# Interleaving the reduction tail of the adaLN modulation generators with the FFN and output-projection matmuls

A Trainium2 kernel in Tile, reviewed for correctness before it was run.

## The reference

~~~python
import math
import jax, jax.numpy as jnp
from jax import lax
import numpy as np
D_MODEL = 1024
BATCH = 1
SEQ = 512
DEPTH = 2
CHUNK = 64
Q_BLOCK = 128
D_MIX = D_MODEL
SSD_WIDTH = D_MIX // 2
SSD_HEAD_DIM = 64
SSD_HEADS = SSD_WIDTH // SSD_HEAD_DIM
SSD_GROUPS = 2
SSD_HPG = SSD_HEADS // SSD_GROUPS
SSD_STATE = 128
SSD_CONV = 4
SSD_CONV_DIM = SSD_WIDTH + 2 * SSD_GROUPS * SSD_STATE
SSD_IN = SSD_WIDTH + SSD_CONV_DIM + SSD_HEADS
FOX_WIDTH = D_MIX // 4
FOX_HEAD_DIM = 64
FOX_HEADS = FOX_WIDTH // FOX_HEAD_DIM
FOX_IN = 3 * FOX_WIDTH + FOX_HEADS
SCONV_WIDTH = D_MIX - SSD_WIDTH - FOX_WIDTH
SCONV_K = 3
SCONV_IN = 3 * SCONV_WIDTH
D_IN_PROJ = SSD_IN + FOX_IN + SCONV_IN
D_FF = 2816
ALPHA = (2 * DEPTH) ** 0.25
BETA = (8 * DEPTH) ** -0.25
LN_EPS = 1e-5
RMS_EPS = 1e-5
N_SUB = 3
kernel_name = "hybrid_ssd_fox_shortconv_macaron_deepnorm_adaln"
def layer_norm(x, g, b):
    xf = x.astype(jnp.float32)
    mu = jnp.mean(xf, axis=-1, keepdims=True)
    var = jnp.mean(jnp.square(xf - mu), axis=-1, keepdims=True)
    return ((xf - mu) * lax.rsqrt(var + LN_EPS) * g + b).astype(x.dtype)
def causal_depthwise_conv(x, w, b=None):
    k_w, ch = w.shape
    y = lax.conv_general_dilated(
        x, w[:, None, :], window_strides=(1,), padding=[(k_w - 1, 0)],
        dimension_numbers=("NWC", "WIO", "NWC"), feature_group_count=ch)
    return y if b is None else y + b
def swiglu_ffn(h, w_in, w_out):
    gate, up = jnp.split(h @ w_in, 2, axis=-1)
    return (jax.nn.silu(gate) * up) @ w_out
def segsum(a):
    t = a.shape[-1]
    cs = jnp.cumsum(a, axis=-1)
    diff = cs[..., :, None] - cs[..., None, :]
    mask = jnp.tril(jnp.ones((t, t), dtype=bool))
    return jnp.where(mask, diff, -jnp.inf)
def ssd_chunked_scan(xdt, a, bm, cm):
    b, seq, g, e, p = xdt.shape
    n = bm.shape[-1]
    nc = seq // CHUNK
    xdt = xdt.reshape(b, nc, CHUNK, g, e, p)
    bm = bm.reshape(b, nc, CHUNK, g, n)
    cm = cm.reshape(b, nc, CHUNK, g, n)
    a = jnp.transpose(a.reshape(b, nc, CHUNK, g, e), (0, 3, 4, 1, 2))
    a_cs = jnp.cumsum(a, axis=-1)
    l_mat = jnp.exp(segsum(a))
    cb = jnp.einsum("bclgn,bcsgn->bgcls", cm, bm)
    y_diag = jnp.einsum("bgcls,bgecls,bcsgep->bclgep", cb, l_mat, xdt)
    decay_states = jnp.exp(a_cs[..., -1:] - a_cs)
    states = jnp.einsum("bclgn,bgecl,bclgep->bcgepn", bm, decay_states, xdt)
    chunk_a = jnp.pad(a_cs[..., -1], ((0, 0), (0, 0), (0, 0), (1, 0)))
    decay_chunk = jnp.exp(segsum(chunk_a))
    states = jnp.concatenate([jnp.zeros_like(states[:, :1]), states], axis=1)
    states_in = jnp.einsum("bgezc,bcgepn->bzgepn", decay_chunk, states)[:, :-1]
    y_off = jnp.einsum("bclgn,bcgepn,bgecl->bclgep", cm, states_in, jnp.exp(a_cs))
    return (y_diag + y_off).reshape(b, seq, g, e, p)
def mamba2_group(proj, conv_w, conv_b, dt_bias, a_log, d_skip, norm_g):
    b, seq, _ = proj.shape
    z, xbc, dt_raw = jnp.split(proj, [SSD_WIDTH, SSD_WIDTH + SSD_CONV_DIM], axis=-1)
    xbc = jax.nn.silu(causal_depthwise_conv(xbc, conv_w, conv_b))
    xs, bm, cm = jnp.split(xbc, [SSD_WIDTH, SSD_WIDTH + SSD_GROUPS * SSD_STATE], axis=-1)
    xs = xs.astype(jnp.float32).reshape(b, seq, SSD_GROUPS, SSD_HPG, SSD_HEAD_DIM)
    bm = bm.astype(jnp.float32).reshape(b, seq, SSD_GROUPS, SSD_STATE)
    cm = cm.astype(jnp.float32).reshape(b, seq, SSD_GROUPS, SSD_STATE)
    dt = jax.nn.softplus(dt_raw.astype(jnp.float32) + dt_bias.astype(jnp.float32))
    dt = dt.reshape(b, seq, SSD_GROUPS, SSD_HPG)
    a_head = -jnp.exp(a_log.astype(jnp.float32)).reshape(SSD_GROUPS, SSD_HPG)
    y = ssd_chunked_scan(xs * dt[..., None], dt * a_head, bm, cm)
    y = y + d_skip.astype(jnp.float32).reshape(SSD_GROUPS, SSD_HPG)[:, :, None] * xs
    y = y.reshape(b, seq, SSD_WIDTH) * jax.nn.silu(z.astype(jnp.float32))
    yg = y.reshape(b, seq, SSD_GROUPS, SSD_WIDTH // SSD_GROUPS)
    yg = yg * lax.rsqrt(jnp.mean(jnp.square(yg), axis=-1, keepdims=True) + RMS_EPS)
    return (yg.reshape(b, seq, SSD_WIDTH) * norm_g).astype(proj.dtype)
def fox_group(proj, f_bias):
    b, seq, _ = proj.shape
    q, k, v, f = jnp.split(proj, [FOX_WIDTH, 2 * FOX_WIDTH, 3 * FOX_WIDTH], axis=-1)
    q = q.reshape(b, seq, FOX_HEADS, FOX_HEAD_DIM)
    k = k.reshape(b, seq, FOX_HEADS, FOX_HEAD_DIM)
    v = v.reshape(b, seq, FOX_HEADS, FOX_HEAD_DIM)
    log_f = jax.nn.log_sigmoid(f.astype(jnp.float32) + f_bias.astype(jnp.float32))
    cum_f = jnp.transpose(jnp.cumsum(log_f, axis=1), (0, 2, 1))
    scale = FOX_HEAD_DIM ** -0.5
    outs = []
    for i in range(seq // Q_BLOCK):
        q0, end = i * Q_BLOCK, (i + 1) * Q_BLOCK
        s = jnp.einsum("bqhd,bkhd->bhqk", q[:, q0:end], k[:, :end]).astype(jnp.float32) * scale
        s = s + cum_f[:, :, q0:end, None] - cum_f[:, :, None, :end]
        mask = jnp.arange(q0, end)[:, None] >= jnp.arange(end)[None, :]
        prob = jax.nn.softmax(jnp.where(mask, s, -jnp.inf), axis=-1)
        outs.append(jnp.einsum("bhqk,bkhd->bqhd", prob.astype(v.dtype), v[:, :end]))
    return jnp.concatenate(outs, axis=1).reshape(b, seq, FOX_WIDTH)
def shortconv_group(proj, conv_w):
    bg, cg, xin = jnp.split(proj, 3, axis=-1)
    return bg * causal_depthwise_conv(cg * xin, conv_w)
def modulate(x, shift, scale):
    return x * (1.0 + scale) + shift
def setup_inputs(seed: int = 0) -> dict:
    key = jax.random.key(seed)
    ks = jax.random.split(key, 24)
    def nrm(k, shape, s):
        return jax.random.normal(k, shape, jnp.float32) * s
    dt0 = jnp.exp(jax.random.uniform(ks[12], (DEPTH, SSD_HEADS), jnp.float32,
                                     minval=math.log(1e-3), maxval=math.log(1e-1)))
    return {
        "x": nrm(ks[0], (BATCH, SEQ, D_MODEL), 1.0),
        "c": nrm(ks[1], (BATCH, D_MODEL), 1.0),
        "ln_in_g": 1.0 + nrm(ks[2], (D_MODEL,), 0.01),
        "ln_in_b": nrm(ks[3], (D_MODEL,), 0.01),
        "ada_w": nrm(ks[4], (DEPTH, D_MODEL, N_SUB * 3 * D_MODEL), 0.5 * D_MODEL ** -0.5),
        "ada_b": nrm(ks[5], (DEPTH, N_SUB * 3 * D_MODEL), 0.01),
        "ffn1_w_in": nrm(ks[6], (DEPTH, D_MODEL, 2 * D_FF), D_MODEL ** -0.5),
        "ffn1_w_out": nrm(ks[7], (DEPTH, D_FF, D_MODEL), BETA * D_FF ** -0.5),
        "mix_w_in": nrm(ks[8], (DEPTH, D_MODEL, D_IN_PROJ), D_MODEL ** -0.5),
        "mix_w_out": nrm(ks[9], (DEPTH, D_MIX, D_MODEL), BETA * D_MIX ** -0.5),
        "ssd_conv_w": nrm(ks[10], (DEPTH, SSD_CONV, SSD_CONV_DIM), SSD_CONV ** -0.5),
        "ssd_conv_b": nrm(ks[11], (DEPTH, SSD_CONV_DIM), 0.01),
        "ssd_dt_bias": dt0 + jnp.log(-jnp.expm1(-dt0)),
        "ssd_a_log": jnp.log(jax.random.uniform(ks[13], (DEPTH, SSD_HEADS), jnp.float32,
                                                 minval=1.0, maxval=16.0)),
        "ssd_d": 1.0 + nrm(ks[14], (DEPTH, SSD_HEADS), 0.01),
        "ssd_norm_g": 1.0 + nrm(ks[15], (DEPTH, SSD_WIDTH), 0.01),
        "fox_f_bias": jax.random.uniform(ks[16], (DEPTH, FOX_HEADS), jnp.float32,
                                         minval=1.0, maxval=5.0),
        "sconv_w": nrm(ks[17], (DEPTH, SCONV_K, SCONV_WIDTH), SCONV_K ** -0.5),
        "ffn2_w_in": nrm(ks[18], (DEPTH, D_MODEL, 2 * D_FF), D_MODEL ** -0.5),
        "ffn2_w_out": nrm(ks[19], (DEPTH, D_FF, D_MODEL), BETA * D_FF ** -0.5),
        "ln_g": 1.0 + nrm(ks[20], (DEPTH, N_SUB, D_MODEL), 0.01),
        "ln_b": nrm(ks[21], (DEPTH, N_SUB, D_MODEL), 0.01),
    }
def reference(x, c, ln_in_g, ln_in_b, ada_w, ada_b, ffn1_w_in, ffn1_w_out,
              mix_w_in, mix_w_out, ssd_conv_w, ssd_conv_b, ssd_dt_bias, ssd_a_log,
              ssd_d, ssd_norm_g, fox_f_bias, sconv_w, ffn2_w_in, ffn2_w_out,
              ln_g, ln_b):
    b = x.shape[0]
    x = layer_norm(x, ln_in_g, ln_in_b)
    c_act = jax.nn.silu(c)
    for l in range(DEPTH):
        mod = (c_act @ ada_w[l] + ada_b[l]).reshape(b, N_SUB, 3, 1, D_MODEL)
        h = modulate(x, mod[:, 0, 0], mod[:, 0, 1])
        y = swiglu_ffn(h, ffn1_w_in[l], ffn1_w_out[l])
        x = layer_norm(ALPHA * x + 0.5 * mod[:, 0, 2] * y, ln_g[l, 0], ln_b[l, 0])
        h = modulate(x, mod[:, 1, 0], mod[:, 1, 1])
        proj = h @ mix_w_in[l]
        p_ssd, p_fox, p_sc = jnp.split(proj, [SSD_IN, SSD_IN + FOX_IN], axis=-1)
        y_ssd = mamba2_group(p_ssd, ssd_conv_w[l], ssd_conv_b[l], ssd_dt_bias[l],
                             ssd_a_log[l], ssd_d[l], ssd_norm_g[l])
        y_fox = fox_group(p_fox, fox_f_bias[l])
        y_sc = shortconv_group(p_sc, sconv_w[l])
        y = jnp.concatenate([y_ssd, y_fox, y_sc], axis=-1) @ mix_w_out[l]
        x = layer_norm(ALPHA * x + mod[:, 1, 2] * y, ln_g[l, 1], ln_b[l, 1])
        h = modulate(x, mod[:, 2, 0], mod[:, 2, 1])
        y = swiglu_ffn(h, ffn2_w_in[l], ffn2_w_out[l])
        x = layer_norm(ALPHA * x + 0.5 * mod[:, 2, 2] * y, ln_g[l, 2], ln_b[l, 2])
    return x
_first_inputs = setup_inputs
def setup_inputs(seed=0):
    import zlib
    import numpy as np
    out = dict(_first_inputs(seed))
    spreads = {}
    factors = {'ln_in_g': 22.481,
     'ln_in_b': 24.184,
     'ada_b': 8.0,
     'ssd_conv_b': 8.0,
     'ssd_a_log': 7.722,
     'ssd_d': 50.471,
     'ssd_norm_g': 52.766,
     'fox_f_bias': 22.672}
    for name, (base, spread) in spreads.items():
        noise = np.random.default_rng([zlib.crc32(name.encode()), seed]).standard_normal(out[name].shape)
        drawn = base * np.exp(spread * noise) if base else spread * noise
        out[name] = __import__('jax').numpy.asarray(drawn.astype(out[name].dtype))
    for name, factor in factors.items():
        out[name] = (out[name] * factor).astype(out[name].dtype)
    return out
_narrow_inputs = setup_inputs
def setup_inputs(seed=0):
    out = dict(_narrow_inputs(seed))
    wider = {'ssd_dt_bias': 4.27,
     'ssd_a_log': 12.0,
     'ssd_d': 3.34,
     'ssd_norm_g': 3.77,
     'fox_f_bias': 12.0}
    for name, times in wider.items():
        mean = out[name].mean()
        out[name] = (mean + times * (out[name] - mean)).astype(out[name].dtype)
    return out
_drawn_inputs = setup_inputs
def setup_inputs(seed=0):
    import zlib
    import numpy as np
    out = dict(_drawn_inputs(seed))
    spreads = {}
    factors = {}
    for name, (base, spread) in spreads.items():
        noise = np.random.default_rng([zlib.crc32(name.encode()), seed]).standard_normal(out[name].shape)
        drawn = base * np.exp(spread * noise) if base else spread * noise
        out[name] = __import__('jax').numpy.asarray(drawn.astype(out[name].dtype))
    for name, factor in factors.items():
        out[name] = (out[name] * factor).astype(out[name].dtype)
    return out
~~~

## The kernel before

This version passed the check below.

Parts that the change does not touch are left out, as marked.

~~~python
from contextlib import ExitStack
import concourse.bass as bass
import concourse.tile as tile
from concourse import mybir
from concourse._compat import with_exitstack
from concourse.masks import make_identity
F32 = mybir.dt.float32
F32R = mybir.dt.float32r
BF16 = mybir.dt.bfloat16
AF = mybir.ActivationFunctionType
ALU = mybir.AluOpType
AX = mybir.AxisListType
P = 128
D = 1024
T = 512
NT = T // P
KD = D // P
DFF = 2816
NPAIR = DFF // 256
DEPTH = 2
ALPHA = (2 * DEPTH) ** 0.25
LN_EPS = 1e-5
RMS_EPS = 1e-5
NEG = -1.0e30
NLONG = 28
NTMP = 9
NW = 6
PAD_W = 16
POS = 1
BPOS = 2
TICK = object()
CR = (2.7, 1.3)
WSZ = 1024
C_Z, C_XS, C_B, C_C, C_DT = 0, 512, 1024, 1280, 1536
C_Q, C_K, C_V, C_F = 1544, 1800, 2056, 2312
C_SB, C_SC, C_SX = 2316, 2572, 2828
class InOrder:
    def __init__(self, tc, eng):
        self.tc, self.eng, self.prev, self.on = tc, eng, None, False
    def __getattr__(self, name):
        f = getattr(self.eng, name)
        def call(*a, **k):
            ins = f(*a, **k)
            if self.on:
                if self.prev is not None:
                    issue_after(self.tc, ins, self.prev)
                self.prev = ins
            return ins
        return call
def issue_after(tc, ins, prev):
    tc.add_manual_dep(ins.ins, prev.ins.name,
                      mybir.DependencyInfo(mybir.DependencyClass.NoSync, mybir.DependencyReason.DATA),
                      reason="issue order")
@with_exitstack
def trunk(ctx, tc, x, c, ln_in_g, ln_in_b, ada_w, ada_b, ffn1_w_in, ffn1_w_out,
          mix_w_in, mix_w_out, ssd_conv_w, ssd_conv_b, ssd_dt_bias, ssd_a_log,
          ssd_d, ssd_norm_g, fox_f_bias, sconv_w, ffn2_w_in, ffn2_w_out,
          ln_g, ln_b, out):
    nc = tc.nc
    pool, sp = nc.gpsimd, nc.sync
    pe, dve, act = (InOrder(tc, e) for e in (nc.tensor, nc.vector, nc.scalar))
    const = ctx.enter_context(tc.tile_pool(name="const", bufs=1))
    def shift(name, words):
        ctx.enter_context(tc.tile_pool(name=name, bufs=1)).tile([P, words], F32, name=name)
    shift("pad0", PAD_W)
    rawp = ctx.enter_context(tc.tile_pool(name="rawp", bufs=2))
    adap = ctx.enter_context(tc.tile_pool(name="adap", bufs=2))
    whp = ctx.enter_context(tc.tile_pool(name="whp", bufs=NW))
    wlp = ctx.enter_context(tc.tile_pool(name="wlp", bufs=NW))
    lp = ctx.enter_context(tc.tile_pool(name="lp", bufs=NLONG))
    tp = ctx.enter_context(tc.tile_pool(name="tp", bufs=NTMP))
    hp = ctx.enter_context(tc.tile_pool(name="hp", bufs=1))
    sm = ctx.enter_context(tc.tile_pool(name="sm", bufs=3))
    psa = ctx.enter_context(tc.tile_pool(name="psa", bufs=4, space=bass.MemoryType.PSUM))
    psb = ctx.enter_context(tc.tile_pool(name="psb", bufs=4, space=bass.MemoryType.PSUM))
    def pa(shape, name):
        return psa.tile(shape, F32, tag="a", name=name)
    def pb(shape, name):
        return psb.tile(shape, F32, tag="b", name=name)
    def slot(shape, dt, name):
        return lp.tile(shape, dt, tag="s", name=name)
    def tmp(shape, name, dt=F32):
        return tp.tile(shape, dt, tag="t", name=name)
    def mm3(ps, lh, ll, rh, rl, first, last):
        pe.matmul(ps, ll, rh, start=first, stop=False)
        pe.matmul(ps, lh, rl, start=False, stop=False)
        mm_last[0] = pe.matmul(ps, lh, rh, start=False, stop=last)
    mm_last = [None]
    def after(ins, prev):
        if prev is not None:
            issue_after(tc, ins, prev)
    ident = const.tile([P, P], F32, name="ident")
    make_identity(nc, ident)
    ones = const.tile([P, P], F32, name="ones")
    pool.memset(ones, 1.0)
    mhalf = const.tile([P, 2], F32, name="mhalf")
    pool.memset(mhalf, -0.5)
    cT = const.tile([P, KD], F32, name="cT")
    xt = [const.tile([P, D], F32, name=f"x{t}") for t in range(NT)]
    def load_x(t):
        sp.dma_start(xt[t], x[0, t * P:(t + 1) * P, :])
    R_CW, R_CB, R_SW, R_NG, NROW = 72, 104, 112, 118, 122
    vT = [const.tile([P, NROW], F32, name=f"vT{l}") for l in range(DEPTH)]
    lnT = const.tile([P, 96], F32, name="lnT")
    firstT = const.tile([P, 32], F32, name="firstT")
    def rows_v(l):
        rows = slot([NROW, P], F32, f"rows{l}")
        act.dma_start(rows[0:72, :], ada_b[l].rearrange("(r p) -> r p", p=P))
        act.dma_start(rows[R_CW:R_CB, :], ssd_conv_w[l].rearrange("k (c p) -> (k c) p", p=P))
        act.dma_start(rows[R_CB:R_SW, :], ssd_conv_b[l].rearrange("(c p) -> c p", p=P))
        act.dma_start(rows[R_SW:R_NG, :], sconv_w[l].rearrange("k (c p) -> (k c) p", p=P))
# ... lines 112 to 129 left out
    identb = const.tile([P, P], BF16, name="identb")
    onesr = const.tile([P, P], F32R, name="onesr")
    upper = const.tile([P, P], F32, name="upper")
    slowr = const.tile([P, P], F32R, name="slowr")
    slow = const.tile([P, P], F32, name="slow")
    qb = const.tile([P, 2, 2, P], F32R, name="qb")
    negmb = const.tile([P, P], BF16, name="negmb")
    sgn12 = const.tile([P, 12], F32, name="sgn12")
# ... lines 138 to 158 left out
    def small_loads(l):
        b = const.tile([P, 12], F32, name=f"bias12{l}")
        sp.dma_start(b[:, 0:4], fox_f_bias[l].partition_broadcast(P))
        sp.dma_start(b[:, 4:12], ssd_dt_bias[l].partition_broadcast(P))
        bias12.append(b)
        na = const.tile([P, 12], F32, name=f"na12{l}")
        sp.dma_start(na[:, 4:12], ssd_a_log[l].partition_broadcast(P))
        pool.memset(na[:, 0:4], -1.0)
        na12.append(na)
        d = const.tile([P, 8], F32, name=f"dbc{l}")
        sp.dma_start(d, ssd_d[l].partition_broadcast(P))
        dbc.append(d)
    def neg_a():
        for na in na12:
            e = act.activation(na[:, 4:12], na[:, 4:12], AF.Exp)
            after(e, act_last[0])
            act_last[0] = e
            dve.tensor_scalar(na[:, 4:12], na[:, 4:12], -1.0, None, op0=ALU.mult)
    gates = {}
    aff = {}
    modA = [None] * 7
    modB = [None] * 7
    ln_done = [None]
    def ada_acc(l, col):
        w = ada_w[l].rearrange("(p k) f -> p k f", k=KD)
        acc = [slot([P, 512], F32, f"acc{l}_{col}_{h}") for h in range(2)]
        for k in range(KD):
            raw = adap.tile([P, D], F32, tag="ra", name=f"ra{l}_{col}_{k}")
            sp.dma_start(raw, w[:, k, col:col + D])
            for h in range(2):
                rk = raw[:, h * 512:(h + 1) * 512]
                if k == 0:
                    after(dve.tensor_scalar(acc[h], rk, cT[:, 0:1], None, op0=ALU.mult), ln_done[0])
                else:
                    dve.scalar_tensor_tensor(acc[h], rk, cT[:, k:k + 1], acc[h],
                                             op0=ALU.mult, op1=ALU.add)
            yield acc
        yield TICK
        yield acc
    def acc_split(acc):
        parts = []
        los = adap.tile([P, 2, 512], F32R, tag="ra", name="gl")
        for h in range(2):
            hi, lo = tmp([P, 512], "gh", F32R), los[:, h]
            act.activation(hi, acc[h], AF.Copy)
            dve.tensor_tensor(lo, acc[h], hi.bitcast(F32), ALU.subtract)
            parts.append((hi, lo))
        return parts
    def acc_sum(ps, hi, lo):
        pe.matmul(ps, onesr, hi, start=True, stop=False)
        pe.matmul(ps, onesr, lo, start=False, stop=True)
    def new_mod(s):
        modA[s] = const.tile([P, KD], F32, name=f"modA{s}")
        modB[s] = const.tile([P, KD], F32, name=f"modB{s}")
    def mod_finish(s, a, b, psc, pss):
        l, j = divmod(s, 3)
        if s == 0:
            shift, scale, g, be = (firstT[:, r + a:r + b] for r in (0, 8, 16, 24))
        else:
            r = j * 24
            shift, scale = vT[l][:, r + a:r + b], vT[l][:, r + 8 + a:r + 8 + b]
            r = 8 * (s - 1)
            g, be = lnT[:, r + a:r + b], lnT[:, 48 + r + a:48 + r + b]
        sc, sh = modA[s][:, a:b], modB[s][:, a:b]
        mt = sm.tile([P, KD], F32, tag="mtmp", name="mtmp", bufs=2)[:, a:b]
        dve.scalar_tensor_tensor(sc, psc, 1.0, scale, op0=ALU.add, op1=ALU.add)
        dve.tensor_tensor(sh, pss, shift, ALU.add)
        dve.tensor_tensor(mt, sc, be, ALU.mult)
        dve.tensor_tensor(sh, sh, mt, ALU.add)
        dve.tensor_tensor(sc, sc, g, ALU.mult)
    def ada_ss(s):
        l, j = divmod(s, 3)
        new_mod(s)
        pres = []
        for which in (1, 0):
            acc = None
            for a in ada_acc(l, (j * 3 + which) * D):
                acc = acc if a is TICK else a
                yield a
            sums = sm.tile([P, KD], F32, tag=f"sums{which}", name=f"sums{which}", bufs=1)
            parts = acc_split(acc)
            yield TICK
            for h in range(2):
                ps = pb([P, 4, P], f"pm{s}_{which}_{h}")
                acc_sum(ps, *parts[h])
                dg = tmp([P, 4, P], "dg")
                dve.tensor_tensor(dg, ps, ident[:, None, :].to_broadcast([P, 4, P]), ALU.mult)
                dve.tensor_reduce(sums[:, h * 4:h * 4 + 4], dg, axis=AX.X, op=ALU.add)
            pres.append(sums)
        mod_finish(s, 0, KD, *pres)
    FIRST = ((0, 4), (4, 3), (7, 1))
    def ada_first(part, which):
        w = ada_w[0].rearrange("(p k) f -> p k f", k=KD)
        kk, nk = FIRST[part]
        n, nb = nk * P, (2, 1, 4)[part]
        c0 = which * D + kk * P
        raws = []
        for k in range(0, KD, nb):
            if part > 0:
                raw = slot([P, nb, n], F32, f"rf{part}_{which}_{k}")
            else:
                raw = (wlp, whp)[which].tile([P, nb, n], F32, tag=("wl", "wh")[which], name=f"rf{part}_{which}_{k}")
            sp.dma_start(raw, w[:, k:k + nb, c0:c0 + n])
            raws += [raw[:, i, :] for i in range(nb)]
        return raws
    def sum_first(part, raws):
        n = FIRST[part][1] * P
        acc = [None, None]
        for which in (1, 0):
            r = raws[(1 - which) * KD:(2 - which) * KD]
            a = acc[which] = tmp([P, n], f"af{part}_{which}")
            for k in range(KD):
                if k == 0:
                    dve.tensor_scalar(a, r[0], cT[:, 0:1], None, op0=ALU.mult)
                else:
                    dve.scalar_tensor_tensor(a, r[k], cT[:, k:k + 1], a, op0=ALU.mult, op1=ALU.add)
                yield acc
    def mod_first(part, acc):
        kk, nk = FIRST[part]
        ps = pb([P, 2, nk], f"pmf{part}")
        for which in (1, 0):
            for j in range(nk):
                pe.matmul(ps[:, which, j:j + 1], acc[which][:, j * P:(j + 1) * P], ones[:, 0:1],
                          start=True, stop=True)
        return lambda: mod_finish(0, kk, kk + nk, ps[:, 1], ps[:, 0])
    def ada_gate(s):
        l, j = divmod(s, 3)
        col = (j * 3 + 2) * D
        gate = [slot([P, 512], F32, f"gate{s}_{h}") for h in range(2)]
        for h in range(2):
            sp.dma_start(gate[h], ada_b[l, col + h * 512:col + h * 512 + 512].partition_broadcast(P))
        acc = None
        for a in ada_acc(l, col):
            acc = acc if a is TICK else a
            yield a
        parts = acc_split(acc)
        yield TICK
        for h in range(2):
            ps = pb([P, 512], f"pg{s}_{h}")
            acc_sum(ps, *parts[h])
            dve.tensor_tensor(gate[h], ps, gate[h], ALU.add)
        gates[s] = gate
    def ln_vectors(s):
        g, b = (ln_in_g, ln_in_b) if s == 0 else (ln_g[(s - 1) // 3, (s - 1) % 3], ln_b[(s - 1) // 3, (s - 1) % 3])
        for n, v in (("g", g), ("b", b)):
            for h in range(2):
                a = slot([P, 512], F32, f"ln{n}{s}_{h}")
                act.dma_start(a, v[h * 512:(h + 1) * 512].partition_broadcast(P))
                aff[s, n, h] = a
    pending = []
    credit = [0.0, 0.0]
    def begin(*gens):
        pending.extend(gens)
        credit[0] = 0.0
        credit[1] = len(pending) and CR[0] if len(gens) > 2 else CR[1]
    def tick():
        credit[0] += credit[1]
        while pending and credit[0] >= 1:
            try:
                if next(pending[0]) is TICK:
                    break
                credit[0] -= 1
            except StopIteration:
                pending.pop(0)
    def drain():
        while pending:
            try:
                next(pending[0])
            except StopIteration:
                pending.pop(0)
    def load(w, c0, r0, k, n, name):
        raw = rawp.tile([P, 2048], F32, tag="raw", name="r" + name)
        v = raw[:, :k * n].rearrange("p (k f) -> p k f", f=n)
        sp.dma_start(v, w[r0:r0 + k * P, c0:c0 + n].rearrange("(k p) f -> p k f", p=P))
        return v
    last = [None]
    def split(v, name, prev=None):
        a, b = v.shape[1], v.shape[2]
        wh = whp.tile([P, WSZ], F32R, tag="wh", name="h" + name)[:, :a * b].rearrange("p (a b) -> p a b", b=b)
        wl = wlp.tile([P, WSZ], F32R, tag="wl", name="l" + name)[:, :a * b].rearrange("p (a b) -> p a b", b=b)
        after(act.activation(wh, v, AF.Copy), last[0])
        after(dve.tensor_tensor(wl, v, wh.bitcast(F32), ALU.subtract), prev)
        return wh, wl
    def cols_unit(w, c0, name, prev=None):
        v = load(w, c0, 0, KD, 256, name)
        return [split(v[:, :, j * P:(j + 1) * P], f"{name}_{j}", prev) for j in range(2)]
    def rows_unit(w, r0, c0, nk, name, prev=None):
        v = load(w, c0, r0, nk, 512, name)
        return [split(v[:, 2 * j:2 * j + 2, :], f"{name}_{j}", prev) for j in range(nk // 2)]
    hT = [None, None]
    def new_hT(s):
        hT[0] = hp.tile([P, KD, T], F32R, tag="hh", name=f"hh{s}")
        hT[1] = hp.tile([P, KD, T], F32R, tag="hl", name=f"hl{s}")
    def ln_stat(t, h, st, piece=None):
        n = 2 * 512 // st.shape[1]
        for i in range(h * 512 // n, (h + 1) * 512 // n):
            if piece is None or i % 2 == piece:
                dve.bn_stats(st[:, i, :], xt[t][:, i * n:(i + 1) * n])
    def new_st(t, n=2):
        return sm.tile([P, n, 6], F32, tag=f"st{t}", name=f"st{t}", bufs=1)
    def ln_mr(st):
        mv = sm.tile([P, 2], F32, tag="mv", name="mv")
        dve.bn_aggr(mv, st)
        ve = sm.tile([P, 1], F32, tag="ve", name="ve")
        dve.tensor_scalar(ve, mv[:, 1:2], LN_EPS, None, op0=ALU.add)
        rs = sm.tile([P, 1], F32, tag="rs", name="rs")
        pool.tensor_tensor(rs, ve, mhalf[:, 0:1], ALU.pow)
        return mv[:, 0:1], rs
    def finish(t, st):
        mu, rs = ln_mr(st)
        prev = None
        for h in range(2):
            hs = slice(h * 512, (h + 1) * 512)
            xh = xt[t][:, hs]
            after(dve.scalar_tensor_tensor(xh, xh, mu, aff[6, "g", h], op0=ALU.subtract, op1=ALU.mult), prev)
            prev = dve.scalar_tensor_tensor(xh, xh, rs, aff[6, "b", h], op0=ALU.mult, op1=ALU.add)
            sp.dma_start(out[0, t * P:(t + 1) * P, hs], xh)
    def ln_norm(t, st):
        mu, rs = ln_mr(st)
        dve.tensor_scalar(xt[t], xt[t], mu, rs, op0=ALU.subtract, op1=ALU.mult)
    last_tile = [None]
    def modulate(s, t, qq=(0, 1), prev=None):
        ts = slice(t * P, (t + 1) * P)
        for q in qq:
            qs = slice(q * 4, q * 4 + 4)
            ps = pb([P, 4, P], f"ptr{s}_{t}_{q}")
            for k in range(4):
                kk = q * 4 + k
                tr = pe.transpose(ps[:, k, :], xt[t][:, kk * P:(kk + 1) * P], ident)
                if k == 0:
                    after(tr, prev)
            hf = tmp([P, 4, P], f"hf{s}_{t}_{q}")
            for k in range(4):
                kk = q * 4 + k
                act.activation(hf[:, k, :], ps[:, k, :], AF.Identity,
                               scale=modA[s][:, kk:kk + 1], bias=modB[s][:, kk:kk + 1])
            act.activation(hT[0][:, qs, ts], hf, AF.Copy)
            ln_done[0] = dve.tensor_tensor(hT[1][:, qs, ts], hf, hT[0][:, qs, ts].bitcast(F32), ALU.subtract)
    def transpose_first(kk):
        ps = pb([P, T], f"ptr0_{kk}")
        for t in range(NT):
            pe.transpose(ps[:, t * P:(t + 1) * P], xt[t][:, kk * P:(kk + 1) * P], ident)
        return ps
    def modulate_first(kk, ps):
        hf = tmp([P, T], f"hf0_{kk}")
        act.activation(hf, ps, AF.Identity, scale=modA[0][:, kk:kk + 1], bias=modB[0][:, kk:kk + 1])
        act_last[0] = act.activation(hT[0][:, kk, :], hf, AF.Copy)
        yield
        ln_done[0] = dve.tensor_tensor(hT[1][:, kk, :], hf, hT[0][:, kk, :].bitcast(F32), ALU.subtract)
    act_last = [None]
    st0 = [new_st(t) for t in range(NT)]
    def ln_in(t):
        ln_stat(t, 0, st0[t])
        yield
        ln_stat(t, 1, st0[t])
        mu, rs = ln_mr(st0[t])
        yield
        nb = sm.tile([P, 1], F32, tag="nb", name="nb")
        dve.scalar_tensor_tensor(nb, mu, -1.0, rs, op0=ALU.mult, op1=ALU.mult)
        act.activation(xt[t], xt[t], AF.Identity, scale=rs, bias=nb)
        yield
    def start():
        for e in (pe, dve, act):
# ... lines 422 to 436 left out
        sums = [sum_first(part, r) for part, r in enumerate(raws)]
        acc = [None] * len(FIRST)
        def go(part, n):
            for _ in range(n):
                acc[part] = next(sums[part])
        units, banks, trs = [[], [], []], [], {}
        def lo(which, j):
            units[which].append(split(v[which][:, :, j * P:(j + 1) * P], f"{("i0_0_0", "i0_0_1", "i0_1_0")[which]}_{j}"))
        def mod(kk, *between):
            m = modulate_first(kk, trs[kk])
            next(m)
            for f in between:
                f()
            for _ in m:
                pass
        def products(k, whiches=(0, 1)):
            for which in whiches:
                for j in range(2):
                    wh, wl = units[which][j]
                    mm3(banks[which][j], wh[:, k, :], wl[:, k, :],
                        hT[0][:, k, :], hT[1][:, k, :], k == 0, k == KD - 1)
        def transposes(*kks):
# ... lines 459 to 462 left out
        lns = [ln_in(t) for t in range(NT)]
        order = [(0, 2), (1, 1), (0, 1), (1, 1), (2, 1), (1, 1)]
        for t, n in order:
            for _ in range(n):
                next(lns[t])
        columns(firstT, rf)
        order = [(2, 1), (3, 1), (2, 1), (3, 1)]
        for t, n in order:
            for _ in range(n):
                next(lns[t])
        fin()
        next(lns[3])
        for which in range(2):
            banks.append([pa([P, T], f"pf0_0_{which}_{j}") for j in range(2)])
        transposes(0, 1, 2)
        go(1, 4)
# ... lines 479 to 487 left out
        transposes(4)
        mod(3, lambda: go(1, 1))
        products(2, (0,))
        transposes(5)
        products(3, (0,))
        lo(1, 0)
        lo(1, 1)
        products(0, (1,))
        products(1, (1,))
        products(2, (1,))
        go(1, 8)
        fin = mod_first(1, acc[1])
        products(3, (1,))
        go(2, 4)
        fin()
        transposes(6)
        mod(4, lambda: go(2, 3))
        products(4)
        mod(5, lambda: go(2, 2))
        products(5)
        mod(6, lambda: go(2, 2))
        transposes(7)
        go(2, 5)
        fin = mod_first(2, acc[2])
        fin()
        products(6)
        mod(7)
        lo(2, 0)
        lo(2, 1)
        products(7)
        for e in (pe, dve, act):
            e.on = False
        last[0] = act_last[0]
        return banks, units[2]
    def x_affine(s, eng):
        ln_vectors(s)
        for t in range(NT):
            for h in range(2):
                xh = xt[t][:, h * 512:(h + 1) * 512]
                eng.tensor_tensor(xh, xh, aff[s, "g", h], ALU.mult)
                eng.tensor_tensor(xh, xh, aff[s, "b", h], ALU.add)
    def fold(s, ps, t, h, first, half, a=0, b=512):
        hs = slice(h * 512 + a, h * 512 + b)
        gy = tmp([P, 512], "gy")[:, a:b]
        ps, gate = ps[:, a:b], gates[s][h][:, a:b]
        if half:
            dve.scalar_tensor_tensor(gy, ps, 0.5, gate, op0=ALU.mult, op1=ALU.mult)
        else:
            dve.tensor_tensor(gy, ps, gate, ALU.mult)
        if first:
            dve.scalar_tensor_tensor(xt[t][:, hs], xt[t][:, hs], ALPHA, gy,
                                     op0=ALU.mult, op1=ALU.add)
        else:
            dve.tensor_tensor(xt[t][:, hs], xt[t][:, hs], gy, ALU.add)
    def by_token(ah, al):
        return lambda t: (ah[:, t * P:(t + 1) * P], al[:, t * P:(t + 1) * P])
    def ffn(s, w_in, w_out):
        for gi, grp in enumerate((range(0, 6), range(6, NPAIR))):
            acts = []
            for jp in grp:
                units, banks = [], []
                for which in range(2):
                    if s > 0 or jp > 0:
                        units.append(next_unit if (s, jp, which) == (0, 1, 0) else cols_unit(w_in, which * DFF + jp * 256, f"i{s}_{jp}_{which}", ln_done[0] if s > 0 and jp == 1 else None))
                        banks.append([pa([P, T], f"pf{s}_{jp}_{which}_{j}") for j in range(2)])
                    tick()
                if s == 0 and jp == 0:
                    banks, order = first_banks, []
                elif jp == 0:
                    order = [(0, KD, a, a + 256, j, which) for a in (0, 256) for which in range(2) for j in range(2)]
                else:
                    order = [(0, KD, 0, T, j, which) for j in range(2) for which in range(2)]
                for i, (ka, kb, a, b, j, which) in enumerate(order):
                    wh, wl = units[which][j]
                    for k in range(ka, kb):
                        mm3(banks[which][j][:, a:b], wh[:, k, :], wl[:, k, :],
                            hT[0][:, k, a:b], hT[1][:, k, a:b], k == 0, k == KD - 1)
                    if jp == 0 and i == POS:
                        last_tile[0](mm_last[0])
                for j in range(2):
                    sg = tmp([P, T], "sg")
                    act.activation(sg, banks[0][j], AF.Silu)
                    af = tmp([P, T], "af")
                    dve.tensor_tensor(af, sg, banks[1][j], ALU.mult)
                    ah = slot([P, T], F32R, f"ah{s}_{jp}_{j}")
                    al = slot([P, T], F32R, f"al{s}_{jp}_{j}")
                    act_last[0] = act.activation(ah, af, AF.Copy)
                    dve.tensor_tensor(al, af, ah.bitcast(F32), ALU.subtract)
                    acts.append(by_token(ah, al))
                if jp == 1:
                    x_affine(s, pool)
                    if s == 0:
                        masks()
                        rows = [(vT[0], rows_v(0)), (vT[1], rows_v(1)), (lnT, rows_ln())]
                        small_loads(0)
                        small_loads(1)
                if s == 0 and jp == 3:
                    for r in rows:
                        columns(*r)
                    neg_a()
            last = gi == 1
            if last:
                if s == 5:
                    ln_vectors(6)
            out_proj(s, w_out, grp[0] * 256, acts, True, not last, last)
    def out_proj(s, w_out, r0, acts, half, first, last):
        n = len(acts)
        end = (s, NT - 1) if s == 5 and last else None
        st = [new_st(t, 4 if end == (s, t) else 2) for t in range(NT)] if last else None
        if last and s < 5:
            new_hT(s + 1)
        for h in range(2):
            ws = []
            for a in range(0, n, 4):
                for wh, wl in rows_unit(w_out, r0 + a * P, h * 512, min(4, n - a), f"o{s}_{r0}_{h}_{a}"):
                    ws += [(wh[:, k, :], wl[:, k, :]) for k in range(2)]
                tick()
            banks = [(pa, pb)[h]([P, 512], f"po{s}_{r0}_{h}_{t}") for t in range(NT)]
            def go(ks, ps, t, a=0, b=512):
                for k in ks:
                    mm3(ps[:, a:b], *acts[k](t), *(w[:, a:b] for w in ws[k]), k == 0, k == n - 1)
            nhead = n if not (last and h == 1) else max(0, n - 10)
            for k in range(nhead):
                for t in range(NT):
                    go((k,), banks[t], t)
            for t in range(NT):
                if h == 1 and end == (s, t):
                    for piece in range(2):
                        a, b = piece * 256, piece * 256 + 256
                        ps = banks[t] if piece == 0 else pa([P, 512], f"po{s}_last")
                        go(range(n), ps, t, a, b)
                        fold(s, ps, t, h, first, half, a, b)
                        ln_stat(t, h, st[t], piece)
                else:
                    go(range(nhead, n), banks[t], t)
                    fold(s, banks[t], t, h, first, half)
                    if last:
                        ln_stat(t, h, st[t])
                if last and h == 1:
                    if s == 5:
                        finish(t, st[t])
                        continue
                    ln_norm(t, st[t])
                    if t == 0:
                        drain()
                    if t > 0:
                        modulate(s + 1, t - 1)
            if last and h == 1 and s < 5:
                last_tile[0] = lambda prev: modulate(s + 1, NT - 1, prev=prev)
    def mixer(s, l):
        w_in, w_out = mix_w_in[l], mix_w_out[l]
        def feat(c0, name, epi, halves=False, between=None):
            us = cols_unit(w_in, c0, name)
            banks = [pa([P, T], f"pj{name}_{j}") for j in range(2)]
            for (a, b) in (((0, 256), (256, 512)) if halves else ((0, 512),)):
                for j in range(2):
                    wh, wl = us[j]
                    for k in range(KD):
                        mm3(banks[j][:, a:b], wh[:, k, :], wl[:, k, :],
                            hT[0][:, k, a:b], hT[1][:, k, a:b], k == 0, k == KD - 1)
                    if between is not None and (a > 0) * 2 + j == BPOS:
                        between(mm_last[0])
            for j in range(2):
                epi(j, banks[j])
        v_l = vT[l]
        def conv_silu(ci, dst):
            def epi(j, ps):
                cc = ci + j
                w = lambda k: v_l[:, R_CW + k * 8 + cc:R_CW + k * 8 + cc + 1]
                acc = slot([P, T], F32, f"cv{s}_{cc}")
                act.activation(acc, ps, AF.Identity, scale=w(3), bias=v_l[:, R_CB + cc:R_CB + cc + 1])
                for sh in (1, 2, 3):
                    dve.scalar_tensor_tensor(acc[:, sh:], ps[:, :T - sh], w(3 - sh), acc[:, sh:],
                                             op0=ALU.mult, op1=ALU.add)
                silus.append(act.activation(acc, acc, AF.Silu))
                after(silus[-1], exp_done)
                dst[cc] = acc
            return epi
        xbc = {}
        silus = []
        v0 = sm.tile([P, NT, 12], F32, tag="v0", name="v0", bufs=1)
        us = []
        for u, (k0, nk) in enumerate(((0, 3), (3, 3), (6, 2))):
            raw = rawp.tile([P, 2048], F32, tag="raw", name=f"rm{s}v{u}")
            v = raw[:, 0:nk * 268].rearrange("p (k f) -> p k f", f=268)
            rs = slice(k0 * P, (k0 + nk) * P)
            sp.dma_start(v[:, :, 0:260], w_in[rs, C_V:C_V + 260].rearrange("(k p) f -> p k f", p=P))
            sp.dma_start(v[:, :, 260:268], w_in[rs, C_DT:C_DT + 8].rearrange("(k p) f -> p k f", p=P))
            us.append(split(v, f"m{s}v{u}"))
        vv = []
        for t in range(NT):
            ts = slice(t * P, (t + 1) * P)
            ps = pa([P, 268], f"pv{s}_{t}")
            for k in range(KD):
                wh, wl = us[k // 3]
                mm3(ps, hT[0][:, k, ts], hT[1][:, k, ts], wh[:, k % 3, :], wl[:, k % 3, :],
                    k == 0, k == KD - 1)
            if t == 1:
                last_tile[0](mm_last[0])
            dve.tensor_tensor(v0[:, t, :], ps[:, 256:268], bias12[l], ALU.add)
            if t % 2 == 0:
                vv.append([slot([P, 2, 256], F32R, f"v{n}{s}_{t}") for n in "hl"])
            vh, vl = (v_[:, t % 2, :] for v_ in vv[-1])
            act.activation(vh, ps[:, 0:256], AF.Copy)
            dve.tensor_tensor(vl, ps[:, 0:256], vh.bitcast(F32), ALU.subtract)
        def s48(name):
            return sm.tile([P, NT, 12], F32, tag=name, name=name, bufs=1)
# ... lines 695 to 716 left out
        def decays(prev):
# ... lines 718 to 723 left out
            edec = sm.tile([P, 3, NT, 8], F32, tag="edec", name="edec", bufs=1)
            exp_done = act.activation(edec, psc, AF.Exp)
            psf = pb([P, NT, 4], f"pcf{s}")
            pe.matmul(psf, upper, a12[:, :, 0:4], start=True, stop=False)
            for j in range(1, NT):
                pe.matmul(psf[:, j:, :], ones, a12[:, 0:NT - j, 0:4], start=False, stop=j == NT - 1)
            cf = tmp([P, NT, P], "cf")
            pool.memset(cf, 0.0)
# ... lines 732 to 757 left out
        for t in range(NT):
# ... lines 759 to 762 left out
            if t % 2 == 0:
                xp = adap.tile([P, 2, 8, 64], F32, tag="ra", name=f"xdt{s}_{t}")
# ... lines 765 to 840 left out
        def ssd_out(i):
            y = xd[i].rearrange("p h d -> p (h d)")
            dve.tensor_tensor(y, y, zs[i], ALU.mult)
            ss = sm.tile([P, 2], F32, tag="ss", name="ss")
# ... lines 845 to 849 left out
            rs = sm.tile([P, 2], F32, tag="rs2", name="rs2")
# ... lines 851 to 881 left out
        def attn(i):
# ... lines 883 to 892 left out
            def scores(h):
                m = max(n, 256)
                ps = pb([P, T], f"pS{s}_{i}_{h}")
                pe.matmul(ps[:, :m], qa[:, h // 2, h % 2, :], kA[h][:, :m], start=True, stop=False)
                pe.matmul(ps[:, :m], qb[:, h // 2, h % 2, :], kB[h][:, :m], start=False, stop=False)
                pe.matmul(ps[:, i * P:n], identb, negmb, start=False, stop=True)
                mx = sm.tile([P, 1], F32, tag="mx", name="mx")
                dve.reduce_max(mx, ps[:, :n], axis=AX.X)
                dve.tensor_scalar(mx, mx, -1.0, None, op0=ALU.mult)
                prob = tmp([P, T], "prob")
                sum_ = sm.tile([P, 1], F32, tag="sme", name="sme")
# ... lines 904 to 907 left out
            def values(pr):
                for j0 in range(0, i + 1, 2):
                    js = range(j0, min(j0 + 2, i + 1))
                    ps = pb([P, 2, 2, P], f"pPT{s}_{i}_{pr}_{j0}")
                    for j in js:
                        for p in range(2):
                            pe.transpose(ps[:, j - j0, p, :], probs[2 * pr + p][:, j * P:(j + 1) * P], ident)
                    pth, ptl = (tmp([P, 2, 2, P], f"pt{n}", F32R)[:, :len(js)] for n in "hl")
                    ps = ps[:, :len(js)]
                    act.activation(pth, ps, AF.Copy)
                    dve.tensor_tensor(ptl, ps, pth.bitcast(F32), ALU.subtract)
# ... lines 919 to 983 left out
        acts += [by_token(*g) for g in gT]
        out_proj(s, w_out, 0, acts, False, True, True)
    first_banks, next_unit = start()
    for s in range(6):
# ... lines 988 to 996 left out
_INS = ['x', 'c', 'ln_in_g', 'ln_in_b', 'ada_w', 'ada_b', 'ffn1_w_in', 'ffn1_w_out',
# ... lines 998 to 1000 left out
_OUTS = [((1, 512, 1024), 'float32')]
def kernel(**inputs):
# ... lines 1003 to 1006 left out
    from concourse.bass_utils import run_bass_kernel_spmd as _run
    nc = _bacc.Bacc("TRN2", target_bir_lowering=False, num_devices=1)
    arrays, args = {}, []
    for name in _INS:
        a = _np.ascontiguousarray(inputs[name])
        arrays[f"in_{name}_dram"] = a
        args.append(nc.dram_tensor(f"in_{name}_dram", a.shape, _mybir.dt.from_np(a.dtype), kind="ExternalInput").ap())
    for i, (shape, dtype) in enumerate(_OUTS):
        dt = _mybir.dt.from_np(_np.dtype(dtype))
        args.append(nc.dram_tensor(f"out_{i}_dram", shape, dt, kind="ExternalOutput").ap())
    with _tile.TileContext(nc) as tc:
        trunk(tc, *args)
    r = _run(nc, [arrays], core_ids=[0])
    got = tuple(r.results[0][f"out_{i}_dram"] for i in range(len(_OUTS)))
    return got[0]
~~~

## The change

The adaLN vectors are accumulated by background generators that `tick()` advances between weight loads. After `acc_split`, the cross-partition sum needs the tensor engine but must wait for ScalarE and VectorE to produce the hi/lo parts. A new `LATE` marker lets the generator stop there, and `resume()` issues the sum in the middle of the current matmul run, so TensorE has other work while the split finishes. If no resume point follows, the next `tick()` or `drain()` continues the generator as before.

~~~diff
--- before.py
+++ after.py
@@ -28,8 +28,9 @@
 PAD_W = 16
 POS = 1
 BPOS = 2
 TICK = object()
+LATE = object()
 CR = (2.7, 1.3)
 WSZ = 1024
 C_Z, C_XS, C_B, C_C, C_DT = 0, 512, 1024, 1280, 1536
 C_Q, C_K, C_V, C_F = 1544, 1800, 2056, 2312
@@ -236,16 +237,18 @@
                 acc = acc if a is TICK else a
                 yield a
             sums = sm.tile([P, KD], F32, tag=f"sums{which}", name=f"sums{which}", bufs=1)
             parts = acc_split(acc)
-            yield TICK
+            yield LATE
             for h in range(2):
                 ps = pb([P, 4, P], f"pm{s}_{which}_{h}")
                 acc_sum(ps, *parts[h])
                 dg = tmp([P, 4, P], "dg")
                 dve.tensor_tensor(dg, ps, ident[:, None, :].to_broadcast([P, 4, P]), ALU.mult)
                 dve.tensor_reduce(sums[:, h * 4:h * 4 + 4], dg, axis=AX.X, op=ALU.add)
             pres.append(sums)
+            if which:
+                yield TICK
         mod_finish(s, 0, KD, *pres)
     FIRST = ((0, 4), (4, 3), (7, 1))
     def ada_first(part, which):
         w = ada_w[0].rearrange("(p k) f -> p k f", k=KD)
@@ -291,9 +294,9 @@
         for a in ada_acc(l, col):
             acc = acc if a is TICK else a
             yield a
         parts = acc_split(acc)
-        yield TICK
+        yield LATE
         for h in range(2):
             ps = pb([P, 512], f"pg{s}_{h}")
             acc_sum(ps, *parts[h])
             dve.tensor_tensor(gate[h], ps, gate[h], ALU.add)
@@ -310,15 +313,26 @@
     def begin(*gens):
         pending.extend(gens)
         credit[0] = 0.0
         credit[1] = len(pending) and CR[0] if len(gens) > 2 else CR[1]
+    late = [False]
     def tick():
         credit[0] += credit[1]
+        late[0] = False
         while pending and credit[0] >= 1:
             try:
-                if next(pending[0]) is TICK:
+                got = next(pending[0])
+                late[0] = got is LATE
+                if got is TICK or got is LATE:
                     break
                 credit[0] -= 1
+            except StopIteration:
+                pending.pop(0)
+    def resume():
+        if late[0]:
+            late[0] = False
+            try:
+                next(pending[0])
             except StopIteration:
                 pending.pop(0)
     def drain():
         while pending:
@@ -563,8 +577,10 @@
                         mm3(banks[which][j][:, a:b], wh[:, k, :], wl[:, k, :],
                             hT[0][:, k, a:b], hT[1][:, k, a:b], k == 0, k == KD - 1)
                     if jp == 0 and i == POS:
                         last_tile[0](mm_last[0])
+                    if i == len(order) // 2 - 1:
+                        resume()
                 for j in range(2):
                     sg = tmp([P, T], "sg")
                     act.activation(sg, banks[0][j], AF.Silu)
                     af = tmp([P, T], "af")
@@ -609,8 +625,10 @@
             nhead = n if not (last and h == 1) else max(0, n - 10)
             for k in range(nhead):
                 for t in range(NT):
                     go((k,), banks[t], t)
+                if k == 0:
+                    resume()
             for t in range(NT):
                 if h == 1 and end == (s, t):
                     for piece in range(2):
                         a, b = piece * 256, piece * 256 + 256
~~~

## The check

The check is the build for the chip, then a run in the instruction-level simulator with its race detector on. The run must end, and the outputs must be finite and agree with the reference within bounds. The ways it can end:

A. it passes
B. a data race: two accesses to the same memory (SBUF, PSUM or DRAM) that nothing orders, a PSUM bank conflict among them
C. a semaphore race: a wait that different increments can meet, or an increment or clear that is not ordered with a wait and can change what the wait sees
D. deadlock or hang: instructions wait on each other for ever, whether the build finds the cycle, the simulator stops, or the run times out
E. NaN or inf turns up in an output or on the way
F. wrong values: finite, but they differ from the reference by more than the check allows
G. a read of memory that was never written or still holds another tile's data, or an access out of bounds
H. the build refuses the kernel: no space, an operand or instruction that the hardware rules do not allow, or a check of the builder such as low-precision accumulation
I. the chip stops the program with an error

## The review, before the run

**Generator protocol.** `tick()` clears `late[0]` on entry and sets it only when the last value is `LATE`, so `pending[0]` is still that generator. Nothing between a tick and its `resume()` changes `pending`. `drain()` can leave `late[0]` true, but every later `resume()` follows a `tick()` that clears it. `StopIteration` inside `resume()` pops correctly. The added `yield TICK` after `which == 1` is swallowed by `resume()`, or costs one tick with its credit kept. Safe.

**Gates in time.** A gate costs 9 credits. At 1.3 per tick its `LATE` comes at tick 8, and the first `fold` follows tick 15. No `KeyError`.

**Accumulation bits.** `acc_sum` uses `start=True` while `out_proj` groups are open, but in a separate bank. The Trainium skill's PSUM page limits that clear to the output's own bank and quadrants. Safe.

**`adap` and the `gh` temporaries.** The generator always finishes the sum before loading its next `raw`. Safe.

**FFN resume point.** The open banks are `pa`, and `resume()` takes `pb`. At `jp == 0` it comes after `last_tile`. With `order = []` it is never called. Safe.

**`out_proj` resume point.** This place deserves the least trust. `banks = [(pa, pb)[h](...) for t in range(NT)]` takes all four `psb` slots when `h == 1`. In the non-last group `nhead = n = 12`, so `resume()` runs after `k == 0`, when all four banks have been written and each needs eleven more k steps.

The resumed code asks for a fifth `pb` tile. A slot is freed only after `fold` reads a bank. The independent matmuls for later k may be scheduled ahead, so PE order alone does not close a cycle.

The temporaries do. `ada_ss` writes `dg = tmp(...)` from that fifth bank, and `fold` writes `gy = tmp(...)`. Both have tag `"t"`, so `dg` must be first written before `gy`. The chain is: `dg` needs `acc_sum`; `acc_sum` needs a `pb` slot; the slot needs `fold`; `fold` needs `gy`; `gy` comes after `dg`. That is a cycle. For `ada_gate` no `tmp` follows `LATE`, so only `ada_ss` is fatal.

**Is it reached?** It needs an `ada_ss` `LATE` on the last `h == 1` tick of the first group. Ticks number 12 for the six pairs, then 13–15 for `h=0` and 16–18 for `h=1`.

The `begin` calls are not shown. `CR` is 2.7 for more than two generators, about double 1.3. Two generators (gate, ss) cost 27 credits, and four (gate, ss, gate, ss) cost 54. Both pairings finish near tick 22 of 34. The mixer also takes both `adap` slots for `xdt`, which suggests the next `ada_ss` already ran during the FFN.

Trace with four generators at 2.7:
- Gate 0 reaches `LATE` at tick 5 and ends at tick 6.
- ss 1, `which=1`, reaches `LATE` at tick 8 and is resumed in the FFN.
- ss 1, `which=0`, reaches `LATE` at tick 11 and ends at tick 12.
- Gate 1 reaches `LATE` at tick 15 and is resumed in `h=0`, where `pb` is free. Credit is 4.5.
- ss 2: tick 16 takes k0–k6 (credit 0.2); tick 17 takes k7 and `TICK` (1.9); tick 18 takes the last acc and `LATE`.

Tick 18 is exactly the fatal place. Swapping the last two generators also puts an `ada_ss` `LATE` there. The same happens again at s=3. Rounding near credit 1.0 at tick 10 does not change the state from tick 15 on.

With 1.3 and two generators, `LATE` falls at ticks 8, 15 and 22, all harmless. With only three generators at s=0, tick 18 would be idle and the change would probably pass; that is the main remaining doubt.

In the last group, `nhead` is 0 for `h == 1`, so there is no resume there. The old `TICK` deferred this sum to tick 19, after the folds in the code.

**Races, numerics, shapes.** Arithmetic and operands are unchanged, and Tile orders the accesses.

Chances: A 0.22, B 0.01, C 0.01, D 0.68, E 0.01, F 0.02, G 0.02, H 0.02, I 0.01.

Forecast: D

## The result

The version deadlocked.

~~~text
DeadlockException: Deadlock detected!
Tile pm2_1_0_1807 (needed by I-1808, InstMatmult from kernel.py::44) is waiting for a slot of tag 'b' of pool 'psb' (bufs=4); all of that tag's slots are held by po0_0_1_0_1791, po0_0_1_1_1792, po0_0_1_2_1793, po0_0_1_3_1794.
Tile pf0_7_0_0_2143 (needed by I-2183, InstMatmult from kernel.py::44) is waiting for a slot of tag 'a' of pool 'psa' (bufs=4); all of that tag's slots are held by pf0_6_0_0_1973, pf0_6_0_1_1974, pf0_6_1_0_2011, pf0_6_1_1_2012.
Tile hi0_8_1_0_2309 (needed by I-2311, InstActivation from kernel.py::44) is waiting for a slot of tag 'wh' of pool 'whp' (bufs=6); all of that tag's slots are held by hi0_7_0_0_2135, hi0_7_0_1_2139, hi0_7_1_0_2155, hi0_7_1_1_2159, hi0_8_0_0_2297, hi0_8_0_1_2301.
Tile ri0_9_1_2443 (needed by I-2444, InstDMACopy from kernel.py::346) is waiting for a slot of tag 'raw' of pool 'rawp' (bufs=2); all of that tag's slots are held by ri0_8_1_2307, ri0_9_0_2431.
If the tiles on a line above must be live at the same time, raise bufs= for their tag or give some of them another tag.
  line 1035, in kernel: with _tile.TileContext(nc) as tc:
~~~

## The repair

A later version passed the same check. Against the failing version:

~~~diff
--- before.py
+++ after.py
@@ -620,19 +620,19 @@
                 tick()
             banks = [(pa, pb)[h]([P, 512], f"po{s}_{r0}_{h}_{t}") for t in range(NT)]
             def go(ks, ps, t, a=0, b=512):
                 for k in ks:
                     mm3(ps[:, a:b], *acts[k](t), *(w[:, a:b] for w in ws[k]), k == 0, k == n - 1)
             nhead = n if not (last and h == 1) else max(0, n - 10)
             for k in range(nhead):
                 for t in range(NT):
                     go((k,), banks[t], t)
-                if k == 0:
+                if k == 0 and h == 0:
                     resume()
             for t in range(NT):
                 if h == 1 and end == (s, t):
                     for piece in range(2):
                         a, b = piece * 256, piece * 256 + 256
                         ps = banks[t] if piece == 0 else pa([P, 512], f"po{s}_last")
                         go(range(n), ps, t, a, b)
                         fold(s, ps, t, h, first, half, a, b)
                         ln_stat(t, h, st[t], piece)
~~~

## Why

**The fault.** In `out_proj`, `banks = [(pa, pb)[h]([P, 512], f"po{s}_{r0}_{h}_{t}") for t in range(NT)]` takes four `pb` tiles when `h == 1`, and `psb` has `bufs=4`. The change adds `if k == 0:` / `resume()` inside the k loop. At that point all four banks have their first write. None has been read yet, because each `fold` stands after the k loop.

If the pending generator is an `ada_ss` that stopped at `LATE`, `resume()` runs `ps = pb([P, 4, P], f"pm{s}_{which}_{h}")`. This is a fifth tile of tag `b`.

**Code order.** Four `po0_0_1_*` tiles come first, then the k = 0 matmuls, then `pm2_1_0` and its `dg`, then the four folds with their `gy`. The numbers fit: between 1794 and 1807 lie twelve, which is four tokens times three matmuls of `mm3`.

**The cycle.**
- `pm2_1_0` comes later in the code than the four holders and waits for one of their slots.
- A holder is released only after its `fold`, which writes `gy`.
- `gy` and `dg` both have tag `t`, and tiles of one tag are first written in code order, so `gy` waits behind `dg`.
- `dg` reads `pm2_1_0`.

**Why tensor-engine order is not the cause.** The message shows matmuls running past the blocked one. The six `wh` slots are held by `hi0_7_*` and `hi0_8_0_*`, so the six weight tiles of this `h == 1` pass and the four of pair 6 have been released. Their readers, all the k steps included, were therefore scheduled. ScalarE also went on, to the weights of pair 8. What stands still is what needs a new tag `t` tile: the folds, and the `sg` and `af` that would free the `pf0_6_*` banks. Tag `t` is not listed as out of slots, which fits an order block rather than exhaustion.

**The other lines of the message follow from this.** `pf0_7_0_0` waits for the `pf0_6` banks. `hi0_8_1_0` waits for weights that pair 7 and pair 8 still need. `ri0_9_1` waits for raw buffers whose splits cannot be written.

**Before the change.** `yield TICK` left the sum to the next `tick()`. After the last tick of the first group's `h == 1` pass, that is the first tick of the next pair, behind the folds; in a pass with `last` set and `s < 5`, `drain()` continues it after the fold of `t == 0`. Within such a pass, the ticks stand before `banks`.

**The repair.** Its one changed line, `if k == 0 and h == 0:`, is the whole cure. With `h == 0` the output banks come from `psa`, so the resumed sum finds `psb` free of them. With `h == 1` a stopped generator is continued by the next `tick()` or by `drain()`. If a tick in the same pass continues it, the sum stands ahead of `banks`; after the first group's pass it stands after the folds, and in a pass with `last` set `drain()` places it after the fold of `t == 0`, as before the change. This removes the cycle rather than hiding it, and it gives up the overlap in `h == 1` passes. The new markers, `tick()`, the FFN resume point and the extra `yield TICK` are kept, so they are not the fault.

**Not settled.** The `begin` calls are left out above, so the credit count that puts `ada_ss(2)` at this place is inferred. The message confirms only that it landed there. The `dg` and `gy` link is derived from the slot rule, since the tool prints neither. Whether a later sub-layer would also have deadlocked is not run.

## On a chip

The build raises the exception on leaving the `TileContext`, so no program results and nothing reaches a chip. The shortage is not only the checker's: the Trainium skill's "PSUM — Partial Sum Buffer" gives eight banks per partition, and the code's two PSUM pools of four reserve all of them. That an emitted program with these waits would hang follows from the code and the slot rule; it was not run.

## The review in hindsight

The review was right. The deciding step was to refuse the simple argument that the tensor engine is stuck ("PE order alone does not close a cycle") and to look for a second shared tag: "`dg` must be first written before `gy`". The tool's list bears out the refusal, because weight slots used after the blocked matmul had already been freed; it prints neither `dg` nor `gy`.

The second deciding step was to count whether the place is reached. The trace with four generators at 2.7 named tick 18, `ada_ss(2)` and its first `which`. The message names `pm2_1_0` against `po0_0_1_*`, exactly that place. The generator list was a guess from lines that are left out, and the review kept 0.22 for a pass on that account, which was fair. Its remark that the same happens again at s=3 was not tested, since the build stopped at the first cycle.

## What to carry to other kernels

When a change moves work into the middle of a loop that holds open accumulators, count the slots of the accumulators' tag at that line: held tiles of that tag plus the tiles of that tag the moved work takes, against the tag's `bufs`. Then follow what frees a held tile, and check whether that consumer writes any tag that the moved work writes first. Scheduling freedom on one engine does not break such a cycle, because first writes within one tag keep code order. For work driven by a credit counter, count where each stop falls on every trip, since one bad alignment is enough.
